# A change to a kernel

A Trainium2 kernel in raw Bass. Each change is traced through the code before it is run; then its result is given, and at the end why.

## The inputs

From the reference program:

~~~python
D_MODEL = 1024
BATCH = 1
SEQ = 512
DEPTH = 1
MEM_LEN = 256
CONV_WIDTH = D_MODEL // 2
CONV_K = 3
ATT_HEADS = 8
HEAD_DIM = 64
ATT_WIDTH = ATT_HEADS * HEAD_DIM
KV_GROUPS = 2
Q_PER_KV = ATT_HEADS // KV_GROUPS
KV_WIDTH = KV_GROUPS * HEAD_DIM
MIX_WIDTH = CONV_WIDTH + ATT_WIDTH
CMP_BLOCK = 32
CMP_STRIDE = 16
CMP_HIDDEN = 256
SLC_BLOCK = 64
N_SELECT = 16
WINDOW = 512
Q_BLOCK = 128
ROPE_THETA = 10000.0
X_HEADS = 4
X_HEAD_DIM = D_MODEL // X_HEADS
D_FF = -(-8 * D_MODEL // (3 * 256)) * 256
EPS = 1e-6
FORCE = 1e4
W_IN_COLS = 3 * CONV_WIDTH + ATT_WIDTH + 6 * KV_WIDTH + 3 * ATT_HEADS
GRID_W = 64
MEM_TOKENS = 256
MLSTM_HEADS = 4
MLSTM_QK_DIM = 64
MLSTM_V_DIM = 128
MLSTM_CHUNK = 64
MLSTM_CONV = 5
NA_HEADS = 8
NA_HEAD_DIM = 32
NA_WIN_ROWS = 8
NA_WIN_COLS = 16
MEM_HEADS = 4
MEM_HEAD_DIM = 64
N_BRANCH = 3
D_FF_2 = 4 * D_MODEL
MLSTM_QK_W = MLSTM_HEADS * MLSTM_QK_DIM
MLSTM_V_W = MLSTM_HEADS * MLSTM_V_DIM
NA_W = NA_HEADS * NA_HEAD_DIM
def setup_inputs(seed=0):
    out = dict(first_inputs(seed))
    for name, value in second_inputs(seed + 1).items():
        if name != "x":
            out[name + "_2"] = value
    return out
def setup_inputs(seed=0):
    import zlib
    import numpy as np
    out = dict(_drawn_inputs(seed))
    spreads = {}
    factors = {'pe_kc': 4.69,
     'conv_b_2': 8.0,
     'b_igate_2': 40.398,
     'g_mlstm_2': 3.849,
     'g_na_q_2': 8.0,
     'g_na_k_2': 8.0,
     'rpb_2': 48.682,
     'g_mem_2': 8.0,
     'g_mem_q_2': 8.0,
     'g_mem_k_2': 8.0}
    for name, (base, spread) in spreads.items():
        noise = np.random.default_rng([zlib.crc32(name.encode()), seed]).standard_normal(out[name].shape)
        drawn = base * np.exp(spread * noise) if base else spread * noise
        out[name] = __import__('jax').numpy.asarray(drawn.astype(out[name].dtype))
    for name, factor in factors.items():
        out[name] = (out[name] * factor).astype(out[name].dtype)
    return out
~~~

## The kernel

This version passes the check below. Parts that the changes do not touch are left out, as marked.

~~~python
from contextlib import ExitStack
import numpy as np
import concourse.bass as bass
from concourse import mybir
F32 = mybir.dt.float32
F32R = mybir.dt.float32r
I32 = mybir.dt.int32
ALU = mybir.AluOpType
ACT = mybir.ActivationFunctionType
X = mybir.AxisListType.X
P = 128
D, S, MEM = 1024, 512, 256
KT, ST, MT = D // P, S // P, MEM // P
EPS = 1e-6
HD = 64
GROUPS, PER_GROUP = 2, 4
# ... lines 17 to 28 left out
NH, ND = 8, 32
# ... lines 30 to 37 left out
ATT_ORDER = (0, 3, 1, 2)
# ... lines 39 to 54 left out
    def __init__(self, group, srcs, kts, cols, split=True):
        self.group, self.srcs, self.kts, self.cols, self.split = group, srcs, kts, cols, split
        self.tiles = []
class Group:
    def __init__(self, name, mode, readers):
        self.name, self.mode, self.readers = name, mode, readers
        self.chunks, self.tiles = [], []
class Plan:
    def __init__(self):
        self.groups, self.chunks, self.tiles = {}, [], []
        self.bank_owner = {}
        self.banks, self.turn = (0, 1, 2, 3), 0
        self.rank = {"A": 0, "V": 0, "H": 0, "X": 0, "N": 0}
    def use(self, *banks):
        self.banks, self.turn = banks, 0
    def tile(self, g):
        n = len(self.tiles)
        bank = self.banks[self.turn % len(self.banks)]
        self.turn += 1
        before = self.bank_owner.get(bank)
        ranks = {}
        for r in g.readers:
            self.rank[r] += 1
            ranks[r] = self.rank[r]
        self.tiles.append((bank, before, ranks))
        self.bank_owner[bank] = n
# ... lines 81 to 86 left out
    def group(self, name, mode, readers):
        g = self.groups[name] = Group(name, mode, readers)
        return g
    def columns(self, name, w, cols, readers="A", banks=None):
        g = self.group(name, "T", readers)
        for i, c0 in enumerate(cols):
            if banks and i in banks:
                self.use(*banks[i])
            c = Chunk(g, [(0, 8, 0, 256, w[:, c0:c0 + 256])], list(range(8)), 256)
            for m in range(2):
                c.tiles.append((self.tile(g), True, True, m, list(range(8))))
            self.chunk(g, c)
    def rows(self, name, w, c0, halves, ntok, readers="A", k0=0, kts=8):
        g = self.group(name, "N", readers)
        for half in range(halves):
            tiles = [self.tile(g) for _ in range(ntok)]
            ks = list(range(kts))
            parts = [ks[i:i + 4] for i in range(0, kts, 4)]
            for i, part in enumerate(parts):
                r0 = (k0 + part[0]) * P
                src = w[r0:r0 + len(part) * P, c0 + 512 * half:c0 + 512 * half + 512]
                c = Chunk(g, [(0, len(part), 0, 512, src)], part, 512)
                for j, n in enumerate(tiles):
                    c.tiles.append((n, i == 0, i == len(parts) - 1, j, part))
                self.chunk(g, c)
def make_plan(a):
    p = Plan()
    w_in = a["w_in"]
    p.rows("q", w_in, 1536, 1, 4)
    p.rows("kv", w_in, 2304, 1, 4)
    p.columns("kcvc", w_in, [2048], readers="V")
    g = p.group("gates", "G", "A")
# ... lines 119 to 121 left out
    for name in ("kc", "vc"):
        g = p.group("cmp_" + name, "C", "A")
# ... lines 124 to 129 left out
    p.use(0, 1)
    p.columns("bg", w_in, [0, 256])
    p.columns("cg", w_in, [512, 768])
    p.columns("xin", w_in, [1024, 1280], readers="V")
    p.columns("kx", a["w_kv_x"], [0, 256, 512, 768])
    p.use(0, 1, 2, 3)
    p.rows("out", a["w_out"], 0, 2, 4, readers="V")
    p.use(0, 1)
    p.rows("vx", a["w_kv_x"], 1024, 2, 2, readers="X")
    p.columns("qx", a["w_q_x"], [0, 256, 512, 768])
    p.use(0, 1, 6, 7)
    p.rows("ox", a["w_o_x"], 0, 2, 4, readers="V")
    p.use(0, 1, 2, 3)
    for s, (k0, n) in enumerate(FF_PARTS):
        g = p.group(f"gu{s}", "T", "A")
        for k in range(k0, k0 + n):
            c = Chunk(g, [(0, 8, 0, 128, a["w_gate_up"][:, k * P:(k + 1) * P]),
                          (0, 8, 128, 256, a["w_gate_up"][:, FF1 + k * P:FF1 + (k + 1) * P])],
                      list(range(8)), 256)
            g.readers = "A"
            c.tiles.append((p.tile(g), True, True, 0, list(range(8))))
            g.readers = "H"
            c.tiles.append((p.tile(g), True, True, 1, list(range(8))))
            p.chunk(g, c)
        if s == 1:
            p.rows("memkv", a["w_mem_kv_2"], 0, 1, 2)
        p.rows(f"down{s}", a["w_down"], 0, 2, 4, k0=k0, kts=n, readers="A" if s == 0 else "V")
    w2 = a["w_in_2"]
    g = p.group("if", "I", "A")
# ... lines 159 to 162 left out
    p.rows("v2", w2, 512, 1, 4)
    p.rows("o2", w2, 1024, 1, 4)
    p.rows("naqk", w2, 1552, 1, 4, readers="N")
    p.rows("navq", w2, 2064, 1, 4)
    p.use(0, 1)
    p.columns("gate2", w2, [2576 + b * D + cp * 256 for cp in range(4) for b in range(3)],
              banks={8: (3,), 9: (2,), 10: (0, 1)})
    p.use(0, 1, 2, 3)
    for cp in range(4):
        g = p.group(f"proj2_{cp}", "T", "V")
# ... lines 173 to 179 left out
    p.rows("out2", a["w_out_2"], 0, 2, 4, readers="V")
# ... lines 181 to 186 left out
        c.before = None
# ... lines 188 to 199 left out
    def tell(self, ins, sem, n=1):
        self.mark(ins, sem, n)
        self.eng.wait_ge(sem, self.count[sem.name])
# ... lines 203 to 211 left out
    for phase, ntok, banks, kt0, gain in (
            ("x", ST, 2, 0, None), ("mem", MT, 2, 0, COL["norm_mem"]),
            ("att", ST, 1, 4, COL["norm_attn_out"]), ("hx", ST, 2, 0, None),
            ("hf", ST, 2, 0, None), ("mem2", MT, 2, 0, COL["g_mem_2"]),
            ("h2", ST, 2, 0, None), ("hm", ST, 1, 0, None),
            ("hna", ST, 1, 4, None), ("h4", ST, 2, 0, None)):
# ... lines 218 to 223 left out
def program(nc, a, out):
    plan = make_plan(a)
    G = plan.groups
    NT = norm_tiles()
    ntile = {(t[0], t[1]): i for i, t in enumerate(NT)}
# ... lines 229 to 235 left out
    with ExitStack() as ctx:
        def sb(name, shape, dt=F32):
            return ctx.enter_context(nc.sbuf_tensor(name, shape, dt))
        def sem(name):
            return ctx.enter_context(nc.semaphore(name))
        xTh, xTl = sb("xT_high", [P, KT, S], F32R), sb("xT_low", [P, KT, S], F32R)
# ... lines 242 to 297 left out
        vbd = at("vbd", o + 2560, [P, GROUPS, 4, HD])
        scb = at("scb", o + 4608, [P, 8, NCMP])
        pc = at("pc", o + 5632, [P, 2, 8, 32])
        pcT = at("pcT", o + 7680, [P, 2, P])
# ... lines 302 to 325 left out
        memkv = at("memkv", 38976, [P, MT, S])
        hsum = at("hsum", 43072, [P, ST, S])
        hna = at("hna", 51264, [P, ST, NH * ND])
        gate_rows = at("gate_rows", 43072, [36, 6, S])
        mem_nat2 = at("mem_nat2", 61440, [P, MT, D])
# ... lines 331 to 333 left out
        memkv_early = at("memkv_early", 57344, [P, MT, S])
# ... lines 335 to 354 left out
        neg_max = share2[0:36, 512:1024]
        gates_row = qbuf[0:24, 1, :]
        hid_nat = [qbuf[0:GROUPS * NCMP, 0, CHID * i:CHID * i + CHID] for i in range(2)]
        bank = [ctx.enter_context(nc.psum_tensor(f"bank{i}", [P, S], F32)) for i in range(8)]
# ... lines 359 to 364 stand in the diff
        v_dram = nc.dram_tensor("window_values", [S, NH * ND], F32, kind="Internal").ap()
        inner_dram = nc.dram_tensor("inner_bias", [NWIN, NH * ROFF, 2 * NWIN], F32, kind="Internal").ap()
        edge_dram = nc.dram_tensor("edge_bias", [2, ROWS, NH * ROFF, NWIN], F32, kind="Internal").ap()
        rpb_pad = nc.dram_tensor("rpb_pad", [1, 64 + NH * ROFF * COFF + 64], F32, kind="Internal").ap()
# ... lines 369 to 371 left out
        dense_done, dense_a, dense_v = sem("dense_done"), sem("dense_evac_act"), sem("dense_evac_dve")
# ... lines 373 to 381 left out
        rms_done, xn_ready, tr_done = sem("rms_done"), sem("xn_ready"), sem("tr_done")
        q_ready, hi_done, lo_done, h_ready = sem("q_ready"), sem("hi_done"), sem("lo_done"), sem("h_ready")
# ... lines 384 to 393 left out
        c_scores, c_shift, c_exp, c_tr, c_trin, c_out, c_used = (
            sem("c_scores"), sem("c_shifted"), sem("c_exp"), sem("c_tr"), sem("c_tr_in"), sem("c_out"), sem("c_used"))
# ... lines 396 to 424 left out
        def evacuated(eng, n):
            for r, rank in plan.tiles[n][2].items():
                eng.wait_ge({"A": dense_a, "V": dense_v, "H": hid_q, "X": vx_taken, "N": n_in}[r], rank)
# ... lines 428 to 490 left out
        def _(sp):
# ... lines 492 to 528 left out
            def late_mem():
                sp.wait_ge(c_used, ST)
                sp.dma_start(mem_nat[:, :, :], a["mem"].rearrange("(j p) d -> p j d", p=P)).then_inc(mem_in, 16)
# ... lines 532 to 550 left out
            def gate_bias_loads():
                sp.wait_ge(s_taken, 4 * ST * PER_GROUP)
# ... lines 553 to 581 left out
            for c in plan.chunks:
# ... lines 583 to 604 left out
                for k0, k1, c0, c1, src in c.srcs:
                    width = c.cols if c.group.mode != "I" else 16
                    dst = slot[:, 0:len(c.kts) * width].rearrange("p (k n) -> p k n", n=width)
# ... lines 608 to 632 left out
        def _(pool):
# ... lines 634 to 652 left out
            def low_parts(upto):
                while done[0] < len(splits) and splits[done[0]].n <= upto:
# ... lines 655 to 665 left out
                    low, full, high = split_slot(c, wl), split_slot(c, raw), split_slot(c, wh).bitcast(F32)
# ... lines 667 to 768 left out
            src = TB[NT[ntile["hna", qt]][3] % 2][:, 0:2 * P].rearrange("p (k t) -> p k t", k=2)
# ... lines 770 to 776 left out
        def _(act):
            own = Own(act, act_chain)
            done = [0]
            def high(upto):
                while done[0] < len(splits) and splits[done[0]].n <= upto:
                    r = done[0]
                    c = splits[r]
                    done[0] += 1
                    act.wait_ge(raw_in[c.n % RAW], loaded[c.n])
                    if c.before is not None:
                        used(act, c.before)
                    if c.group.name == "vx" and c.home is not None:
                        act.wait_ge(pv_done, 2 * ST * PER_GROUP)
                    if c.group.name == "gu0" and c.home is not None:
                        act.wait_ge(x_out, 2 * XH)
                    if c.group.name == "up0" and c.home is not None:
                        group_used(act, "proj2_3")
                    if c.group.mode == "I":
                        act.wait_ge(spread_zero, 1)
                    top, full = split_slot(c, wh), split_slot(c, raw)
                    if c.n in first_rank:
                        own.mark(act.copy(top[:, 0:LOW], full[:, 0:LOW]), wh_first)
                        top, full = top[:, LOW:], full[:, LOW:]
                    own.tell(act.copy(top, full), wh_done)
# ... lines 801 to 807 left out
            def hi(i):
                if NT[i][0] in FREE:
                    group_used(act, FREE[NT[i][0]])
                for b in range(NT[i][2]):
                    r = NT[i][3] + b
# ... lines 813 to 819 stand in the diff
            def hi_grid(qt):
                act.wait_ge(tr_done, NT[ntile["hna", qt]][3] + 1)
                parts = turned_grid(qt, 0)
                for dst, src in parts[:-1]:
                    own.link(act.copy(dst, src))
                dst, src = parts[-1]
                own.tell(act.copy(dst, src), hi_done)
            def evac(group, write, between=None):
                g = G[group]
                for c in g.chunks:
                    high(c.n + 1)
                    for n, first, last, m, ks in c.tiles:
                        if last and "A" in plan.tiles[n][2]:
# ... lines 833 to 843 left out
            high(0)
            hi(ntile["x", 0])
            stat(("x", 1), h[:, 1, :], D)
            stat(("x", 2), h[:, 2, :], D)
            hi(ntile["x", 1])
            stat(("x", 3), h[:, 3, :], D)
            high(1)
            hi(ntile["x", 2])
            hi(ntile["x", 3])
# ... lines 853 to 936 left out
                    hi(ntile["mem", s - MEM_STEP - 1])
# ... lines 938 to 943 left out
            high(G["out"].chunks[1].n)
            act.wait_ge(o_taken, 2 * ST)
            stat(("att", ATT_ORDER[3]), yatt[:, ATT_ORDER[3], :], 512)
            for j in ATT_ORDER:
                hi(ntile["att", j])
            def post_halves(group, yname, hname, src_ready, following, later=None):
                g = G[group]
                summed = yname == "yf"
                def square(t, acc):
                    half, j = t // 4, t % 4
                    cs = slice(512 * half, 512 * half + 512)
                    n = g.tiles[t]
                    if summed and half == 0:
                        evacuated(act, n)
# ... lines 958 to 962 left out
                for c in g.chunks[:2]:
                    high(c.n + 1)
# ... lines 965 to 968 left out
                high(g.chunks[2].n + 1)
                own.link(act.activation(rms[:, 63:64], eps_col[:, 0:1], ACT.Sqrt))
                high(g.chunks[3].n + 1)
                for j in range(ST):
                    i = STATS.index((yname, j))
                    if j == ST - 1:
                        high(following.n + 1)
# ... lines 976 to 984 stand in the diff
            def residual_stat(hname, j, src_ready):
                act.wait_ge(h_ready, src_ready + j + 1)
                stat((hname, j), h[:, j, :], D)
            def vx_out(j):
                g = G["vx"]
                high(g.chunks[j].n + 1)
                if j % 2:
                    for t in (j - 1, j):
                        n = g.tiles[t]
                        act.wait_ge(dense_done, n + 1)
                        own.tell(act.copy(vx[:, t % 2, 512 * (t // 2):512 * (t // 2) + 512], tile_bank(n)[:, :]),
                                 vx_taken)
            post_halves("out", "yo", "hx", 0, G["vx"].chunks[0], G["vx"].chunks[2])
# ... lines 998 to 1000 left out
            def x_high(hd):
                for dt in range(2):
                    act.wait_ge(x_out, 2 * hd + dt + 1)
                    own.tell(act.copy(oxTh[:, 2 * hd + dt, :], bank[2 + dt][:, :]), x_hi)
            def x_pt(hd):
# ... lines 1006 to 1008 left out
                own.tell(act.copy(xprobT[:, 0, :], TB[0][:, :]), x_pta)
            for it in range(XH * ST):
# ... lines 1011 to 1013 left out
                own.tell(act.activation(xprob[:, it % 2, :], SB[it % 2][:, 0:MEM], ACT.Exp,
                                        bias=small[:, it % 2:it % 2 + 1],
                                        accum_out=small[:, 2 + it % 2:3 + it % 2]), x_exp)
                pieces_out(head_pieces(it))
                if it % 4 == 0 and it:
# ... lines 1019 to 1024 stand in the diff
            ht = 0
            for s in range(3):
                for c in G[f"gu{s}"].chunks:
                    high(c.n + 1)
# ... lines 1029 to 1034 left out
                    if s and c is G[f"gu{s}"].chunks[0]:
                        group_used(act, f"down{s - 1}")
                    own.tell(act.copy(hidh[:, HID_SLOT[ht], :], qbuf[:, ht % 2, :]), hid_hi)
                    ht += 1
                if s == 0:
                    act.wait_ge(mem2_in, 16)
                    stat(("mem2", 0), mem_nat2[:, 0, :], D)
                    stat(("mem2", 1), mem_nat2[:, 1, :], D)
                    evac("down0", lambda t, src: own.tell(
                        act.copy(ynat[:, t % 4, 512 * (t // 4):512 * (t // 4) + 512], src[:, :]), dense_a))
                    hi(ntile["mem2", 0])
                    hi(ntile["mem2", 1])
                elif s == 1:
                    evac("memkv", lambda t, src: own.tell(act.copy(memkv_early[:, t, :], src[:, :]), dense_a))
                    evac("down1", None)
                else:
                    post_halves("down2", "yf", "h2", 8, G["if"].chunks[0])
            own.link(act.copy(memkv[:, 0, :], memkv_early[:, 0, :]))
            own.tell(act.copy(memkv[:, 1, :], memkv_early[:, 1, :]), memkv_moved)
            def if_out(t, src):
                own.link(act.copy(gate_rows[:, 0, :], src[0:36, :]))
                own.tell(act.copy(gate_rows[:, 1, :], src[64:100, :]), dense_a)
            evac("if", if_out)
            act.wait_ge(b2_const, 1)
            evac("qk2", lambda t, src: own.tell(act.copy(qkc[:, t, 2:S + 2], src[:, :]), dense_a))
# ... lines 1060 to 1194 left out
                hi(ntile["hm", j])
# ... lines 1196 to 1235 left out
                    hi(ntile["h4", j - 1])
            hi(ntile["h4", 3])
            for s in range(4):
                for c in G[f"up{s}"].chunks:
                    high(c.n + 1)
                    for n, *_ in c.tiles:
# ... lines 1242 to 1248 left out
                        own.tell(act.copy(hidh[:, (ht - 22) % 8, :], qbuf[:, ht % 2, :]), hid_hi)
                        ht += 1
                for c in G[f"dn{s}"].chunks:
                    high(c.n + 1)
        @block.vector
        def _(dve):
            own = Own(dve, dve_chain)
            def xn(phase, j, width):
                i = ntile[phase, j]
                k = STATS.index((phase, j))
                dve.wait_ge(rms_done, k + 1)
                own.link(dve.reciprocal(rms[:, k:k + 1], rms[:, k:k + 1]))
                if i >= 2:
                    dve.wait_ge(tr_done, NT[i - 2][3] + NT[i - 2][2])
                if phase == "x":
                    dve.wait_ge(vec_tr, 1)
                    for b in range(2):
                        cs = slice(S * b, S * b + S)
                        ins = dve.scalar_tensor_tensor(out=stage[:, i % 2, cs], in0=h[:, j, cs], scalar=rms[:, k:k + 1],
                                                       in1=SB[b][:, :], op0=ALU.mult, op1=ALU.mult)
                        own.tell(ins, xn_ready) if b else own.link(ins)
                    return
                if phase in NATURAL:
                    dve.wait_ge(gnat_in, 16 * (NATURAL.index(phase) + 1))
                    own.tell(dve.scalar_tensor_tensor(out=stage[:, i % 2, :], in0=h[:, j, :], scalar=rms[:, k:k + 1],
                                                      in1=gnat[phase == "h4"][:, :], op0=ALU.mult, op1=ALU.mult),
                             xn_ready)
                    return
                dst = mem_nat[:, j, :] if phase == "mem" else stage[:, i % 2, 0:width]
                own.tell(dve.tensor_scalar(dst, SOURCES[phase][:, j, :], rms[:, k:k + 1], None, ALU.mult), xn_ready)
            def lows(phase, j):
                i = ntile[phase, j]
                for b in range(NT[i][2]):
                    r = NT[i][3] + b
# ... lines 1283 to 1289 stand in the diff
                first, gain = NT[i][3], NT[i][5]
                for b in range(NT[i][2]):
# ... lines 1292 to 1298 stand in the diff
                    else:
                        gv = gcol[:, gain + 4 * b:gain + 4 * b + n]
                        own.tell(dve.tensor_tensor(q, src, bc(gv[:, :, None], [P, n, P]), ALU.mult), q_ready)
                if between:
                    between()
                for b in range(NT[i][2]):
                    r = first + b
                    dst, n = turned(i, b, 1)
                    top, _ = turned(i, b, 0)
                    dve.wait_ge(hi_done, r + 1)
                    q = qbuf[:, r % 2, 0:n * P].rearrange("p (k t) -> p k t", k=n)
                    own.tell(dve.tensor_tensor(dst, q, top.bitcast(F32), ALU.subtract), lo_done)
# ... lines 1311 to 1314 left out
            xn("x", 0, D)
            lows("x", 0)
            xn("x", 1, D)
            xn("x", 2, D)
            lows("x", 1)
            xn("x", 3, D)
            lows("x", 2)
            lows("x", 3)
            dve.wait_ge(vec_tr, 2)
            own.link(dve.tensor_copy(gcol[:, 0:NCOL], SB[0][:, 0:NCOL]))
            own.link(dve.tensor_copy(peT[:, :, :], SB[0][:, P:P + 2 * CMP].rearrange("p (i c) -> p i c", i=2)))
# ... lines 1326 to 1361 left out
            def rope_k(j):
                evacuated(dve, G["kv"].tiles[j])
                dve.wait_ge(rot_tr, 4 + j - 1)
                for br in range(2):
                    src = kvn[:, j, 256 * br:256 * br + P].rearrange("p (g d) -> p g d", g=GROUPS)
                    dst = qrot[:, j % 2, br * P:br * P + P].rearrange("p (g d) -> p g d", g=GROUPS)
# ... lines 1368 to 1371 left out
            def rot_copy(r):
                dve.wait_ge(rot_tr, r + 1)
                n = 4 if r < 4 else 2
                dst = qT if r < 4 else kT
# ... lines 1376 to 1445 left out
            for c in range(ST):
# ... lines 1447 to 1463 left out
                if c:
                    dve.wait_ge(c_out, c)
                own.tell(dve.tensor_copy(pcT[:, :, :], TB[0][:, 0:2 * P].rearrange("p (g q) -> p g q", g=2)), c_trin)
                dve.wait_ge(c_out, c + 1)
# ... lines 1468 to 1513 left out
            first, second, third, last = ATT_ORDER
# ... lines 1515 to 1518 left out
            xn("att", second, 512)
            ql("att", first)
            xn("att", third, 512)
            ql("att", second)
            xn("att", last, 512)
            ql("att", third)
            ql("att", last)
            def post_halves(group, yname, hname, gains, squared):
# ... lines 1527 to 1550 left out
                for t in range(ST):
                    take(t)
                for t in range(ST):
                    scale(t)
# ... lines 1555 to 1563 stand in the diff
                for it in range(items):
                    c = it % 2
                    dve.wait_ge(scores, it + 1)
                    if it >= 2:
                        dve.wait_ge(exp_, it - 1)
                    own.tell(dve.tensor_reduce(small[:, c:c + 1], SB[c][:, 0:MEM], X, ALU.max, negate=True), mx)
# ... lines 1570 to 1579 left out
            def copy_t(hd, tr, pts, outs, probT_):
# ... lines 1581 to 1584 left out
                own.tell(dve.tensor_copy(probT_[:, 1, :], TB[1][:, :]), pts)
            def x_low(hd):
                for dt in range(2):
                    dve.wait_ge(x_hi, 2 * hd + dt + 1)
                    own.tell(dve.tensor_tensor(oxTl[:, 2 * hd + dt, :], bank[2 + dt][:, :],
# ... lines 1590 to 1592 left out
            post_halves("ox", "yx", "hf", 2, 8)
# ... lines 1594 to 1599 left out
            for s in range(3):
# ... lines 1601 to 1614 left out
                for t in range(8 if s == 1 else 0):
                    if t == 0:
                        evacuated(dve, G["down0"].tiles[7])
                    half, j = t // 4, t % 4
# ... lines 1619 to 1681 left out
            def head_norm(i):
                src, heads, d = head_source(i)
                v = lambda z: z.rearrange("p (h d) -> p h d", h=heads)
                dst = stage[:, i % 2, S:S + heads * d]
# ... lines 1686 to 1691 left out
            def head_copy(i):
                dve.wait_ge(n_tr, i + 1)
                t = HEADS[i]
                dst, j, n = (naT, t, 4) if t < 4 else (qmT, t - 4, 2) if t < 8 else (kmT, t - 8, 2)
# ... lines 1696 to 1795 left out
            for g in range(NH * ST // 2 + 1):
# ... lines 1797 to 1808 left out
                if g >= 1 and (g - 1) % 2 == 1:
# ... lines 1810 to 1814 left out
                    own.tell(dve.tensor_copy(nprobT[:, 1, 0:w], TB[1][:, 0:w]), a_ptv)
                if g == 10:
                    dve.wait_ge(a_out, 8)
                    own.tell(dve.tensor_copy(hraw, bank[2][:, :]), a_half)
# ... lines 1819 to 1834 left out
            for half, o in enumerate((hraw, bank[3][:, :])):
                r = small[:, 32 + 16 * half:48 + 16 * half]
                ins = dve.tensor_tensor(
                    hna[:, :, 4 * ND * half:4 * ND * half + 4 * ND].rearrange("p q (h d) -> p q h d", h=4),
# ... lines 1839 to 1850 stand in the diff
                for (dst, src), (top, _) in parts[:-1]:
                    own.link(dve.tensor_tensor(dst, src, top.bitcast(F32), ALU.subtract))
                (dst, src), (top, _) = parts[-1]
                own.tell(dve.tensor_tensor(dst, src, top.bitcast(F32), ALU.subtract), lo_done)
# ... lines 1855 to 1860 left out
            for cp in range(4):
                for m in range(2):
                    dve.wait_ge(gate_ready, 2 * cp + m + 1)
                    gate = [g[:, k, :] for g, b0, b1 in sg(2 * cp + m) for k in range(b1 - b0)]
                    for b in range(3):
                        src = tile_in(f"proj2_{cp}", 3 * m + b)
                        dst = qbuf[:, m, :] if b == 0 else stage[:, 0, (b - 1) * S:b * S]
                        own.tell(dve.tensor_tensor(dst, gate[b], src[:, :], ALU.mult), dense_v)
# ... lines 1869 to 1873 left out
            def onto_h(name, t):
                half, j = t // 4, t % 4
                src = tile_in(name, t)
                y = h[:, j, 512 * half:512 * half + 512]
                own.tell(dve.tensor_tensor(y, y, src[:, :], ALU.add), dense_v)
            for t in range(4):
# ... lines 1880 to 1888 stand in the diff
                    evacuated(dve, n)
                    own.tell(dve.tensor_tensor(qbuf[:, ht % 2, :], silu[:, ht % 2, :], silu[:, ht % 2, :], ALU.mult),
                             hid_q)
                    hid_low()
# ... lines 1893 to 1896 left out
        def _(pe):
            def keep_warm(n, unused):
                for _ in range(n):
                    pe.matmul(unused[:, 0:P], ident[:, :], ident[:, :], start=True, stop=True)
            def transpose_blocks(dst, src, n, width=P):
                for b in range(n):
                    mm = pe.transpose(dst[:, b * P:b * P + P], src[:, b * width:(b + 1) * width], ident[:, :])
                return mm
            def turn(phase, j):
                i = ntile[phase, j]
                pe.wait_ge(xn_ready, i + 1)
                for b in range(NT[i][2]):
# ... lines 1909 to 1915 stand in the diff
                        else:
                            pe.wait_ge(q_ready, last[6] + r - 2 - last[3] + 1)
# ... lines 1918 to 1924 stand in the diff
                return pe.matmul(ps, al, bh, start=False, stop=last)
            def by_token(name, xh, xl, phase, first=0, low=None, base=0, onto=None):
                c = G[name].chunks
                for i in (0, 1):
                    if low:
                        pe.wait_ge(low, base + c[i].kts[-1] + 1)
                    for k in range(first if i == 0 else 0, ST):
                        product(c[i], k, xh, xl)
                last_half(c, xh, xl, phase, onto)
            def last_half(c, xh, xl, phase, onto=None):
                def add_row(j):
                    t = G[onto].tiles[ST + j]
                    evacuated(pe, t)
                    pe.matmul(tile_bank(c[3].tiles[j][0])[:, :], ident[:, :], ynat[:, j, S:D], start=False, stop=False)
                def rest(j):
                    product(c[3], j, xh, xl, between=(lambda: add_row(j)) if onto else None)
                product(c[2], 0, xh, xl)
                product(c[2], 1, xh, xl)
                rest(0)
                rest(1)
                product(c[2], 2, xh, xl)
                rest(2)
# ... lines 1947 to 1953 stand in the diff
                lag = 1 if phase == "hf" else 0
# ... lines 1955 to 1962 stand in the diff
                for c, k in tiles:
                    product(c, k, xTh, xTl, part=(S // 2, S))
            def dense(name, xh, xl, ntok=S, low=None, base=0, skip=0):
                for c in G[name].chunks[skip:]:
                    if low:
                        pe.wait_ge(low, base + c.kts[-1] + 1)
                    for k in range(len(c.tiles)):
                        product(c, k, xh, xl, ntok)
# ... lines 1971 to 1976 left out
            def product(c, k_tile, xh, xl, ntok=S, piece=None, part=None, between=None):
                if True:
# ... lines 1979 to 1981 left out
                    elif k_tile == 0 and not piece:
                        pe.wait_ge(raw_in[c.n % RAW], loaded[c.n])
                    if c.split:
                        width = len(c.kts) * c.cols
                        th, tl = homes[c.home] if c.home is not None else (wh[:, c.turn, :], wl[:, c.turn, :])
                        ch = th[:, 0:width].rearrange("p (k n) -> p k n", k=len(c.kts))
                        cl = tl[:, 0:width].rearrange("p (k n) -> p k n", k=len(c.kts))
                    else:
                        craw = raw[:, c.n % RAW, :].rearrange("p (i n) -> p i n", n=CHID)
                    for n, first, last, m, ks in c.tiles[k_tile:k_tile + 1]:
                        t0, t1 = part or (0, ntok)
                        if first and not piece and not t0 and plan.tiles[n][1] is not None:
                            evacuated(pe, plan.tiles[n][1])
# ... lines 1995 to 2048 left out
            def turned_ready(phase, ntok):
                t = [t for t in NT if t[0] == phase][ntok - 1]
                pe.wait_ge(lo_done, t[3] + t[2])
# ... lines 2052 to 2062 left out
            def vectors():
                pe.wait_ge(rows_in_s, 16 * (len(VECS) + 2 * GROUPS))
# ... lines 2065 to 2079 left out
            def turn_rot(r):
# ... lines 2081 to 2083 left out
                transpose_blocks(TB[r % 2], qrot[:, r % 2, :], 4 if r < 4 else 2).then_inc(rot_tr, 1)
# ... lines 2085 to 2094 left out
            product(last, 0, fk, None)
            turn_rot(6), turn_rot(7)
            evacuated(pe, G["gates"].tiles[0])
# ... lines 2098 to 2101 left out
            def turn_hidden(i):
                evacuated(pe, G[("cmp_kc", "cmp_vc")[i]].tiles[0])
                for m in range(2):
                    mm = pe.transpose(hidT[i][:, m, :], hid_nat[i][:, m * P:(m + 1) * P],
                                      ident[0:GROUPS * NCMP, 0:GROUPS * NCMP])
                mm.then_inc(cmp_turned, 1)
            evacuated(pe, G["kcvc"].tiles[1])
            first, last = G["cmp_vc"].chunks
            product(first, 0, fv, None)
            turn_hidden(0)
            product(last, 0, fv, None)
# ... lines 2113 to 2115 left out
            for g in range(GROUPS):
                for m in range(2):
                    pe.matmul(TB[0][0:NCMP, g * HD:(g + 1) * HD], hidk[:, m, g * NCMP:(g + 1) * NCMP], w2k[:, m, :],
                              start=m == 0, stop=m == 1)
            turn_hidden(1)
            keep_warm(3, bank[3])
            pe.wait_ge(cmp_kv_in, 2)
            for g in range(GROUPS):
                for m in range(2):
                    mm = pe.matmul(TB[1][:, g * HD:(g + 1) * HD], hidv[:, m, g, :, :].rearrange("p r j -> p (r j)"),
                                   w2v[:, m, :], start=m == 0, stop=m == 1)
            mm.then_inc(cmp_kv, 1)
            keep_warm(10, bank[3])
            pe.wait_ge(kc_rot, 1)
# ... lines 2130 to 2135 stand in the diff
                for t in range(PER_GROUP):
                    for g in range(GROUPS):
                        ps = slice(HD * g, HD * g + HD)
                        o = t * NCMP
                        mm = pe.matmul(SB[g][:, o:o + NCMP], qT[ps, t, c * P:(c + 1) * P], kcT[ps, 0:NCMP],
# ... lines 2141 to 2146 stand in the diff
                    pe.wait_ge(c_trin, c)
                for g in range(GROUPS):
# ... lines 2149 to 2162 stand in the diff
                    n = (qt + 1) * P
                    if s:
                        pe.wait_ge(s_taken, 2 * s)
                    for g in range(GROUPS):
# ... lines 2167 to 2172 stand in the diff
                if 1 <= s <= len(ITEMS):
                    i = s - 1
                    k = ITEMS[i][0] + 1
                    for g, evac_sem in ((0, pt_a), (1, pt_v)):
                        pe.wait_ge(s_exp, 2 * i + g + 1)
                        if g == 1 and s in (8, 9):
                            pe.wait_ge(o_taken, 1)
                            keep_warm(15 - s, bank[2])
                        if i:
                            pe.wait_ge(evac_sem, i)
                        transpose_blocks(TB[g], prob[:, i % 2, g, :], k).then_inc(pt_done, 1)
                if s >= 2:
                    i = s - 2
                    qt, br, t = ITEMS[i]
# ... lines 2187 to 2192 stand in the diff
                            pe.wait_ge(conv_q, 4)
                    for g in range(GROUPS):
                        o = (PER_GROUP * g + t) * HD
                        for k in range(qt + 1):
                            for qs in HALVES:
                                mm = pe.matmul(bank[2 + br][qs, o:o + HD], probT[:, i % 2, g, k, qs],
# ... lines 2199 to 2201 left out
                if s == SUM_STEP:
                    pe.wait_ge(s_taken, 2 * s + 2)
                    keep_warm(5, SB[0])
                    pe.wait_ge(conv_sq, 4)
                    pe.wait_ge(o_taken, 2)
                    for j in range(ST):
                        for ct in range(4):
                            for qs in QUARTERS:
                                o = (ct % 2) * S + j * P + qs.start
                                mm = pe.matmul(bank[3][qs, j:j + 1], stage[:, ct // 2, o:o + 32], ones[:, 0:1],
                                               start=ct == 0, stop=ct == 3)
                    mm.then_inc(conv_ss, 1)
                if s == SUM_STEP + 1:
                    pe.wait_ge(conv_rms, 1)
                    pe.wait_ge(conv_inv, 1)
                    pe.matmul(bank[3][:, :], ones[:, :], cdiag[:, :, :], start=True, stop=True).then_inc(conv_bc, 1)
                if MEM_STEP <= s < MEM_STEP + 2:
                    turn("mem", s - MEM_STEP)
            pe.wait_ge(conv_lo, 4)
            c = G["out"].chunks
            for k in range(ST):
                if k >= 2:
                    pe.wait_ge(o_taken, 2 * ST - 3 + k)
                product(c[0], k, xTh, xTl)
                turn("att", ATT_ORDER[k])
            for k in range(ST):
                row = NT[ntile["att", k]]
                pe.wait_ge(lo_done, row[3] + row[2])
# ... lines 2230 to 2240 left out
            for it in range(XH * ST + 2):
                if it < XH * ST:
# ... lines 2243 to 2252 left out
                    if it in (12, 14):
                        if it == 12:
                            pe.wait_ge(x_lo, 4)
                        product(G["ox"].chunks[0], (it - 12) // 2, oxTh, oxTl)
                if 1 <= it <= XH * ST:
                    i = it - 1
                    hd, qt = i // ST, i % ST
                    if it == XH * ST:
                        pe.wait_ge(x_exp, it - 1)
                        product(G["ox"].chunks[0], 2, oxTh, oxTl)
# ... lines 2263 to 2266 left out
                    for k in range(2):
                        mm = pe.transpose(TB[k][:, qt * P:(qt + 1) * P], xprob[:, i % 2, k * P:(k + 1) * P], ident[:, :])
                    mm.then_inc(x_tr, 1)
                if it % 4 == 1 and it > 1:
                    hd = it // 4 - 1
                    if hd == XH - 1:
                        pe.wait_ge(x_exp, XH * ST)
                        keep_warm(3, SB[1])
                    pe.wait_ge(x_pta, hd + 1)
                    pe.wait_ge(x_ptv, hd + 1)
                    for dt in range(2):
                        if hd:
                            pe.wait_ge(x_lo, 2 * (hd - 1) + dt + 1)
                        for k in range(2):
                            o = hd * XD + dt * P
                            mm = pe.matmul(bank[2 + dt][:, :], vx[:, k, o:o + P], xprobT[:, k, :],
                                           start=k == 0, stop=k == 1)
                        mm.then_inc(x_out, 1)
            product(G["ox"].chunks[0], 3, oxTh, oxTl)
            pe.wait_ge(x_lo, 8)
            by_token("ox", oxTh, oxTl, "hf", first=ST)
# ... lines 2288 to 2294 stand in the diff
                if s < 2:
                    dense(f"down{s}", hidh, hidl, low=hid_lo, base=ht)
                else:
# ... lines 2298 to 2305 stand in the diff
            dense("o2", xTh, xTl)
            pe.wait_ge(gr_em, 1)
            for a_i, row in enumerate((0, 5)):
                for t in range(ST):
                    o = (a_i * ST + t) * 36
                    mm = pe.transpose(TB[0][:, o:o + 36], gate_rows[:, row, t * P:(t + 1) * P], ident[0:36, 0:36])
            mm.then_inc(gr_tr, 1)
            dense("naqk", xTh, xTl)
            def turn_heads(i):
# ... lines 2315 to 2319 left out
                transpose_blocks(TB[i % 2], stage[:, i % 2, S:2 * S], 4 if i < 4 else 2).then_inc(n_tr, 1)
            first, last = G["navq"].chunks
            for k in range(ST):
                turn_heads(k)
                product(first, k, xTh, xTl)
            turn_heads(4)
            product(last, 0, xTh, xTl)
            turn_heads(5)
            for k in range(1, ST):
                product(last, k, xTh, xTl)
# ... lines 2330 to 2336 left out
            for n in G["navq"].tiles:
                evacuated(pe, n)
# ... lines 2339 to 2344 left out
            def mem_turn(a):
                pe.wait_ge(m_norm, a + 1)
                transpose_blocks(mturn, mprob[:, a % 2, :], MT).then_inc(m_tr, 1)
# ... lines 2348 to 2448 left out
            for g in range(pairs + 2):
# ... lines 2450 to 2457 left out
                if 1 <= g <= pairs:
# ... lines 2459 to 2463 left out
                    transpose_blocks(TB[i % 2], nprob[:, i % 2, :], w // P).then_inc(a_tr, 1)
# ... lines 2465 to 2519 left out
~~~

## The check

Each version is built for the chip and then run in the instruction-level simulator with its race detector on. The run must end, and the outputs must be finite and agree with the reference within bounds. A version can fail by a data race, a semaphore race, a deadlock, NaN or inf, wrong values, a read of memory that it has not written, or a refusal by the build. The simulator fills memory that was never written with NaN and refuses most reads of bytes that still belong to an earlier tile.

## Change 1, to the kernel above

~~~diff
--- before.py
+++ after.py
@@ -359,6 +359,12 @@
         TB, SB = (bank[4], bank[5]), (bank[6], bank[7])
         QB = (bank[6], bank[7], bank[0], bank[1])
         hidT = [t[:, 0:2 * 64].rearrange("p (m j) -> p m j", m=2)[:, :, 0:GROUPS * NCMP] for t in SB]
+        WIDE = ("hx", "hf", "h2", "h4")
+        def turn_bank(i, b):
+            phase, j = NT[i][0], NT[i][1]
+            if phase in WIDE:
+                return (TB, SB)[j % 2][b]
+            return (bank if phase == "mem" else TB)[(NT[i][3] + b) % 2]
         mscore, mturn = TB[1][:, 0:MEM], TB[1][:, MEM:2 * MEM]
         mout = [bank[2][:, 2 * (LV + 1):2 * (LV + 1) + P], bank[3][:, 2 * (LV + 1):2 * (LV + 1) + P]]
         gate_dram = nc.dram_tensor("gate_dram", [8, 3, P, S], F32, kind="Internal").ap()
@@ -813,7 +819,7 @@
                     dst, n = turned(i, b, 0)
                     if NT[i][0] in DIRECT:
                         act.wait_ge(tr_done, r + 1)
-                        own.tell(act.copy(dst, TB[r % 2][:, 0:n * P].rearrange("p (k t) -> p k t", k=n)), hi_done)
+                        own.tell(act.copy(dst, turn_bank(i, b)[:, 0:n * P].rearrange("p (k t) -> p k t", k=n)), hi_done)
                         continue
                     act.wait_ge(q_ready, NT[i][6] + b + 1)
                     own.tell(act.copy(dst, qbuf[:, r % 2, 0:n * P].rearrange("p (k t) -> p k t", k=n)), hi_done)
@@ -976,9 +982,11 @@
                     square(4 + j, rms[:, i:i + 1])
                     own.tell(act.activation(rms[:, i:i + 1], rms[:, i:i + 1], ACT.Sqrt, bias=rms[:, 56 + j:57 + j],
                                             scale=1.0 / D), rms_done)
-                    if j:
+                    if j == 2:
+                        hi(ntile[hname, 1])
+                    residual_stat(hname, j, src_ready)
+                    if j % 2:
                         hi(ntile[hname, j - 1])
-                    residual_stat(hname, j, src_ready)
                 if later:
                     high(later.n)
                 hi(ntile[hname, 3])
@@ -1019,6 +1027,7 @@
                     x_pt(it // 4 - 1)
                 if it % 4 == 2 and it > 4:
                     x_high(it // 4 - 1)
+            high(G["ox"].chunks[1].n)
             x_pt(XH - 1)
             x_high(XH - 1)
             post_halves("ox", "yx", "hf", 4, G["gu0"].chunks[0])
@@ -1283,7 +1292,7 @@
                     dst, n = turned(i, b, 1)
                     top, _ = turned(i, b, 0)
                     dve.wait_ge(hi_done, r + 1)
-                    own.tell(dve.tensor_tensor(dst, TB[r % 2][:, 0:n * P].rearrange("p (k t) -> p k t", k=n),
+                    own.tell(dve.tensor_tensor(dst, turn_bank(i, b)[:, 0:n * P].rearrange("p (k t) -> p k t", k=n),
                                                top.bitcast(F32), ALU.subtract), lo_done)
             def ql(phase, j, between=None):
                 i = ntile[phase, j]
@@ -1292,7 +1301,7 @@
                     r = first + b
                     _, n = turned(i, b, 1)
                     dve.wait_ge(tr_done, r + 1)
-                    src = (bank if phase == "mem" else TB)[r % 2][:, 0:n * P].rearrange("p (k t) -> p k t", k=n)
+                    src = turn_bank(i, b)[:, 0:n * P].rearrange("p (k t) -> p k t", k=n)
                     q = qbuf[:, r % 2, 0:n * P].rearrange("p (k t) -> p k t", k=n)
                     if gain is None:
                         own.tell(dve.tensor_copy(q, src), q_ready)
@@ -1555,9 +1564,11 @@
                 for j in range(ST):
                     scale_last(j)
                     residual(j)
-                    if j:
+                    if j == 2:
+                        lows(hname, 1)
+                    xn(hname, j, D)
+                    if j % 2:
                         lows(hname, j - 1)
-                    xn(hname, j, D)
                 lows(hname, 3)
             post_halves("out", "yo", "hx", 1, 0)
             def attention(scores, mx, exp_, normed, tr, pts, outs, prob_, probT_, items, final):
@@ -1839,12 +1850,12 @@
                     o.rearrange("p (q h d) -> p q h d", q=ST, h=4),
                     bc(r.rearrange("p (q h) -> p q h", q=ST)[:, :, :, None], [P, ST, 4, ND]), ALU.mult)
                 own.tell(ins, xn_ready, ST) if half else own.link(ins)
+            for j in range(ST):
+                lows("hm", j)
             for t in range(2):
                 dve.wait_ge(m_hi, t + 1)
                 own.tell(dve.tensor_tensor(hmTl[:, 6 + t, :], qmT[:, t, :], hmTh[:, 6 + t, :].bitcast(F32),
                                            ALU.subtract), m_lo)
-            for j in range(ST):
-                lows("hm", j)
             for j in range(ST):
                 dve.wait_ge(hi_done, NT[ntile["hna", j]][3] + 1)
                 parts = list(zip(turned_grid(j, 1), turned_grid(j, 0)))
@@ -1880,9 +1891,11 @@
                 onto_h("out2", t)
             for j in range(ST):
                 onto_h("out2", 4 + j)
-                if j:
+                if j == 2:
+                    lows("h4", 1)
+                xn("h4", j, D)
+                if j % 2:
                     lows("h4", j - 1)
-                xn("h4", j, D)
             lows("h4", 3)
             for s in range(4):
                 for n in G[f"up{s}"].tiles:
@@ -1909,7 +1922,13 @@
                     r = NT[i][3] + b
                     if phase == "mem" and j == 0:
                         evacuated(pe, G["xin"].tiles[2 + b])
-                    if r >= 2:
+                    if phase == "hf" and j == 1:
+                        evacuated(pe, G["ox"].tiles[2 + b])
+                    if phase in WIDE and j >= 2:
+                        pe.wait_ge(lo_done, r - 3)
+                    elif phase in WIDE and j == 1:
+                        pass
+                    elif r >= 2:
                         last = next(t for t in NT if t[3] <= r - 2 < t[3] + t[2])
                         if last[0] in DIRECT:
                             pe.wait_ge(lo_done, r - 1)
@@ -1918,7 +1937,7 @@
                     src = mem_nat[:, j, 512 * b:512 * b + 512] if phase == "mem" else \
                         hna[:, j, :] if phase == "hna" else hsum[:, j, :] if phase == "hm" else \
                         stage[:, i % 2, 512 * b:512 * b + 512]
-                    transpose_blocks((bank if phase == "mem" else TB)[r % 2], src, 2 if phase == "hna" else 4).then_inc(tr_done, 1)
+                    transpose_blocks(turn_bank(i, b), src, 2 if phase == "hna" else 4).then_inc(tr_done, 1)
             def three(ps, ah, al, bh, bl, first, last):
                 pe.matmul(ps, ah, bh, start=first, stop=False)
                 pe.matmul(ps, ah, bl, start=False, stop=False)
@@ -1947,7 +1966,7 @@
                 turn(phase, 0)
                 product(c[2], 3, xh, xl)
                 if phase != "h4":
-                    keep_warm(4, bank[2] if phase == "hf" else SB[0])
+                    keep_warm(2, bank[2] if phase == "hf" else SB[0])
                 turn(phase, 1)
                 rest(3)
             def first_tiles(tiles, phase):
@@ -1955,8 +1974,6 @@
                 turned_ready(phase, 2)
                 for i, (c, k) in enumerate(tiles):
                     product(c, k, xTh, xTl, part=(0, S // 2))
-                    if phase == "hf" and i == 2:
-                        keep_warm(4, bank[3])
                     if 0 <= i - lag < 2:
                         turn(phase, 2 + i - lag)
                 low_all(phase)
@@ -2130,6 +2147,14 @@
             pe.transpose(TB[0][:, 0:NCMP], kcr[0:NCMP, :], ident[0:NCMP, 0:NCMP]).then_inc(kc_tr, 1)
             pe.wait_ge(kcT_ready, 1)
             pe.wait_ge(cmp_kv_in, 6)
+            def compressed_values(c):
+                pe.wait_ge(c_trin, c + 1)
+                if c:
+                    pe.wait_ge(c_used, c)
+                for g in range(GROUPS):
+                    mm = pe.matmul(bank[3][:, g * 256:(g + 1) * 256], pcT[:, g, :],
+                                   vbd[:, g, :, :].rearrange("p r d -> p (r d)"), start=True, stop=True)
+                mm.then_inc(c_out, 1)
             for c in range(ST):
                 if c:
                     pe.wait_ge(c_shift, c)
@@ -2141,6 +2166,8 @@
                                        start=True, stop=True)
                         if t == PER_GROUP - 1:
                             mm.then_inc(c_scores, 1)
+                if c:
+                    compressed_values(c - 1)
                 x_pieces(cmp_pieces(c))
                 pe.wait_ge(c_exp, c + 1)
                 if c:
@@ -2149,14 +2176,6 @@
                     mm = pe.transpose(TB[0][:, g * P:(g + 1) * P],
                                       pc[:, c % 2, 4 * g:4 * g + 4, :].rearrange("p h j -> p (h j)"), ident[:, :])
                 mm.then_inc(c_tr, 1)
-                pe.wait_ge(c_trin, c + 1)
-                if c:
-                    pe.wait_ge(c_used, c)
-                for g in range(GROUPS):
-                    mm = pe.matmul(bank[3][:, g * 256:(g + 1) * 256], pcT[:, g, :],
-                                   vbd[:, g, :, :].rearrange("p r d -> p (r d)"), start=True, stop=True)
-                mm.then_inc(c_out, 1)
-            pe.wait_ge(c_used, ST)
             for s in range(STEPS):
                 if s < len(ITEMS):
                     qt, br, t = ITEMS[s]
@@ -2167,6 +2186,8 @@
                         ps = slice(HD * g, HD * g + HD)
                         pe.matmul(SB[g][:, 0:n], qT[ps, t, qt * P:(qt + 1) * P], kT[ps, br, 0:n],
                                   start=True, stop=True).then_inc(s_done, 1)
+                if s == 0:
+                    compressed_values(ST - 1)
                 if s == KX_STEP:
                     low_all("mem")
                 x_pieces(item_pieces(s))
@@ -2187,6 +2208,8 @@
                     pe.wait_ge(pt_a, i + 1)
                     pe.wait_ge(pt_v, i + 1)
                     ph = i // PER_GROUP
+                    if i == PER_GROUP:
+                        pe.wait_ge(c_used, ST)
                     if i % PER_GROUP == 0 and ph >= 2:
                         pe.wait_ge(o_taken, ph - 1)
                         if s == SUM_STEP + 4:
@@ -2288,7 +2311,12 @@
             first_tiles([(c, k) for c in G["gu0"].chunks[:2] for k in range(2)], "hf")
             ht = 0
             for s in range(3):
-                dense(f"gu{s}", xTh, xTl, skip=0 if s else 2)
+                if s == 1:
+                    c = G["gu1"].chunks[0]
+                    product(c, 0, xTh, xTl)
+                    turn("mem2", 1)
+                    product(c, 1, xTh, xTl)
+                dense(f"gu{s}", xTh, xTl, skip=(2, 1, 0)[s])
                 if s == 1:
                     low_all("mem2")
                     dense("memkv", mem2Th, mem2Tl)
@@ -2298,8 +2326,7 @@
                     by_token("down2", hidh, hidl, "h2", low=hid_lo, base=ht, onto="down1")
                 ht += len(G[f"gu{s}"].chunks)
                 if s == 0:
-                    for j in range(MT):
-                        turn("mem2", j)
+                    turn("mem2", 0)
             first_tiles([(G["if"].chunks[0], 0)] + [(G["qk2"].chunks[0], k) for k in range(2)], "h2")
             dense("qk2", xTh, xTl, skip=1)
             dense("v2", xTh, xTl)
~~~

### Trace

1. The diff, in order.
 - `turn_bank`: phases hx, hf, h2 and h4 turn into TB (banks 4, 5) for even j and SB (banks 6, 7) for odd j.
 - `hi`, `lows`, `ql` read through `turn_bank`.
 - ACT and DVE `post_halves`: `hi`/`lows` of rows 0 to 2 are reordered.
 - ACT: an added `high(G["ox"].chunks[1].n)` before the last `x_pt`.
 - DVE: `lows("hm")` moves ahead of the `m_lo` pair; the h4 loop is reordered.
 - PE `turn`: new waits, and none for a WIDE j of 1 except hf's `evacuated(pe, G["ox"].tiles[2 + b])`.
 - `keep_warm` is cut to 2, and a bank 3 `keep_warm` is removed.
 - `compressed_values(c)` (bank 3, pcT, `c_out`) is delayed by one trip; `c_used` moves to item 4.
 - `turn("mem2", 1)` moves into gu1.

2. Compressed attention. In trip c=1, PE waits `c_shift` 1, writes SB scores, then `compressed_values(0)` waits `c_trin` 1 and raises `c_out` to 1. DVE trip 0 waits for `c_out` 1 after its pcT copy. Can that block PE? PE needs `c_shift` 1 and `c_trin` 1 for this, and `c_trin` 1 is raised before the DVE wait. The shift's line is left out, but PE waits `c_exp` 1 before the transpose that feeds the copy, so nothing printed closes a cycle. For c=3, the values are formed at s == 0 after `c_trin` 4. TB[0] is next written at s = 1, after that wait. At s = 0, SB is rewritten without `c_shift` 4, but `c_exp` 4 has been waited for, and the exponentials follow the shift by the semaphore names; the deciding DVE lines are left out.

3. Does removing `pe.wait_ge(c_used, ST)` expose bank 3? The branch output goes to `bank[2 + br]`, and `if i == PER_GROUP: pe.wait_ge(c_used, ST)` guards item 4. Items 0 to 3 would have to be br 0; the ITEMS order is left out, though the per-phase `o_taken` counts agree with that.

4. WIDE reuse for j ≥ 2. Take a phase whose first r is R. Tile j=2, b=0 has r = R+4 and waits `lo_done` ≥ R+1. The earlier tenant of TB[0] is j=0, b=0, with row R, whose low raises `lo_done` to R+1. For j=3, b=1, r = R+7 waits R+4, and row R+3 (j=1, b=1) is the tenant of SB[1]. The low follows `hi_done`, so ACT's read is finished too. These counts close.

5. Post-halves order for deadlock. ACT at j=1 does the row 1 stat, then `hi(0)`; at j=2 it does `square(6)`, `hi(1)`, then the row 2 stat. DVE at j=1 does `xn(1)` then `lows(0)`; at j=2 it does `scale_last(2)`, `residual(2)`, `lows(1)`, `xn(2)`. PE issues `rest(2)`, `turn 0`, `product(c[2],3)`, `turn 1`, `rest(3)`. Tile 6 is finished by `rest(2)` before any turn, so `square(6)` and `scale_last(2)` can run. `turn 1` needs only `xn(1)` and, for hf, the `evacuated` wait on ox tiles 2 and 3, which the first half's products do not depend on. `turn 2` comes after `rest(3)`, in `first_tiles`. No cycle.

6. What lives in SB when j=1 turns? For hx, "out" was planned under `p.use(0, 1, 2, 3)`, so banks 6 and 7 hold only consumed attention scores and, in bank 6, the unread output of `keep_warm`. For h2, down2 also uses banks 0 to 3, and hf's row 3 was lowered long before. For hf, the plan says `p.use(0, 1, 6, 7)` then `p.rows("ox", a["w_o_x"], 0, 2, 4, readers="V")`. `use` resets `turn` to 0 and `tile` takes `self.banks[self.turn % len(self.banks)]`. Half 0 makes tiles 0 to 3 in banks 0, 1, 6, 7, and half 1 makes tiles 4 to 7 again in banks 0, 1, 6, 7. So ox tile 2 and ox tile 6 share bank 6, and ox tiles 3 and 7 share bank 7.

7. Does the new hf wait cover tiles 6 and 7? `evacuated(pe, G["ox"].tiles[2 + b])` waits for `dense_v` at the rank of tile 2 or 3. That was already waited for when `product(c[2], 2)` and `product(c[2], 3)` began tiles 6 and 7, through `evacuated(pe, plan.tiles[n][1])`. It adds nothing about the second half.

8. Run `last_half` for hf by hand. `product(c[2], 2)` and `rest(2)` complete tile 6 in bank 6. `turn("hf", 0)` writes banks 4 and 5. `product(c[2], 3)` puts the first four K slices of tile 7 into bank 7. `keep_warm(2, bank[2])` is harmless. Then `turn("hf", 1)` waits `xn_ready` for row 1 and transposes four blocks into `SB[0]` = bank 6 and four into `SB[1]` = bank 7.

9. Could `xn_ready` for row 1 imply that tile 6 was read? On DVE the loop is `scale_last(j)`, `residual(j)`, ..., `xn(hname, j, D)`. `xn("hf", 1)` is issued in trip 1; `scale_last(2)`, the second-half work of row 2, comes in trip 2. The body of `scale_last` is left out, but the loop before it takes and scales only `range(ST)`, and ACT's printed `square(4 + j, ...)` reads tile 4+j at j=2, after row 1's stat. Row 1's `rms_done` needs only `residual_stat(.., 1)`, which precedes `square(6)`. So nothing orders ACT's read of bank 6 before PE's transposes into bank 6. The Trainium skill's PSUM page also makes two engines in one bank and quadrant at once a collision.

10. Bank 7 is worse in value: the transposes overwrite the partial sum of tile 7 (512 columns, all partitions), after which `rest(3)` continues with the second chunk, whose `first` is False. Tile 7 is then wrong on every schedule. The same overlap means that `rest(3)`, issued straight after `turn 1`, writes bank 7 while ACT's `hi(1)` and DVE's `lows(1)` read `SB[1]` for row 1. `rest(3)` has no wait on `lo_done`, so that pair is unordered too.

11. Remaining places. mem2: `evac("down0")` runs `high` up to gu1's first chunk, so `product(c, 0)` before `turn("mem2", 1)` can proceed while ACT sits in `hi`. `high(ox.chunks[1].n)` only brings forward a copy that `post_halves` made first anyway; its slot's earlier user is left out. For the hm reorder, each `lows` waits its own `hi_done` count, and no printed line makes ACT's hm copies need `m_lo`.

12. Weighing: ox tiles 6 and 7 of the second half lie in banks 6 and 7, where hf row 1 is now turned, with a wait naming the wrong half. Unordered accesses by PE against ACT and DVE are certain there, and the race detector should meet them during the run, before any output comparison could show the spoilt tile 7. The forecast is a data race in PSUM.

Verdict before the run: it fails with a data race (chance of passing: 4 in 100).

### Result

The version failed with a data race.

~~~text
PsumBankConflict: PSUM bank conflict (core 0): PE WRITE(bank6) and the earlier Activation READ(bank6) both use PSUM bank 6, partitions 0-31, and nothing orders them: the earlier instruction is Activation instruction #338 and engine PE is only synchronized with Activation instructions through #335.
Prior Instruction I-2918 : ACT Activation wait:S[dense_done]>=60 out=[dt.bfloat16@junk_set:[[1024, 128], [1, 512]], dt.float32@rms_set+22:[[64, 128], [1, 1]]] in=[dt.float32@bank6_set:[[512, 128], [1, 512]], 0, 1, 0] func=ActivationFunctionType.Square  update:S[y_squared]++1
Current Instruction I-10894 :  PE Matmult wait:S[dense_evac_dve]>=17 out=[dt.float32@bank6_set:[[512, 128], [1, 128]]] in=[dt.float32@ident_set:[[128, 128], [1, 128]], dt.float32@stage_set+1024:[[2048, 128], [1, 128]]] start_tensor_calc=True stop_tensor_calc=True is_transpose=True tile_size=(128, 128) tile_position=(0, 0) 
~~~

## Trying a fix

Steps 6 to 10 found this. PE's transpose for hf row 1 waits `dense_evac_dve` 17, ox tile 2's rank, while Activation #338, after `dense_done` 60, squares ox tile 6 in bank 6. Tiles 6 and 7 need banks 2 and 3; hf's `keep_warm` must leave bank 2.

~~~diff
--- before.py
+++ after.py
@@ -138,5 +138,5 @@
     p.rows("vx", a["w_kv_x"], 1024, 2, 2, readers="X")
     p.columns("qx", a["w_q_x"], [0, 256, 512, 768])
-    p.use(0, 1, 6, 7)
+    p.use(0, 1, 6, 7, 0, 1, 2, 3)
     p.rows("ox", a["w_o_x"], 0, 2, 4, readers="V")
     p.use(0, 1, 2, 3)
@@ -1967,5 +1967,5 @@
                 product(c[2], 3, xh, xl)
                 if phase != "h4":
-                    keep_warm(2, bank[2] if phase == "hf" else SB[0])
+                    keep_warm(2, SB[0])
                 turn(phase, 1)
                 rest(3)
~~~

Ox tiles 6 and 7 move to banks 2 and 3, free after `x_lo` 8, so the wait on tiles 2 and 3 covers what banks 6 and 7 hold. `keep_warm` follows `xn_ready` of row 0, likely after all first-half takes. The tiles of gu0 in banks 2 and 3 now wait for ox tiles 6 and 7, which DVE releases without needing them. The left-out readers and the h4 and hm reorderings, not yet reached, remain the risk. Chance of passing: 77 in 100.

The patched version passed the check.

The run confirms the patch in the simulator; the patched version was not run on a chip. It cures the fault: banks 6 and 7 then hold ox tiles 2 and 3, which the new wait names. It gives up no part of the change, but ties gu0's second chunk to the release of ox tiles 6 and 7. That the first-half takes precede `keep_warm` in `SB[0]` was a guess at left-out lines. Neither hunk was tested alone.

## Why change 1 failed

The rule is the message's: two engines' accesses to one PSUM bank and partitions must be ordered. A wait on a bank's earlier tenant does not order the later one. Before the change hf's rows were turned into `TB`, banks 4 and 5, where the plan places no ox tile.

A chip would be harmed. By the code the transposes overwrite tile 7's partial sum in bank 7, and the Trainium skill's PSUM page says colliding readers mostly get wrong data.

The trace in hindsight. The forecast was right. Step 1 is inexact on the `post_halves` order: the calls for rows 0 and 2 move behind the next row's stat or `xn`, while those for row 1 keep their place. Step 9 decided it, on the bank count of step 6 and the wrong-half wait of step 7. The second fault, step 10's overwrite of tile 7 with `rest(3)` running against the readers of `SB[1]`, was not reached by the first run; the patched version lacks it, since tile 7 is then in bank 3. Steps 2, 3, 9 and 11 leaned in part on left-out lines: the DVE shift, the ITEMS order, `scale_last`'s body and the weight slot's earlier user. The patched version keeps the edits of steps 2, 3 and 11, and its pass found no fault in them in the simulator. Step 9's doubt is settled for ACT by the message, since nothing orders its read of bank 6 before PE's write.

To carry over. When a transpose is moved to other PSUM banks, list every tile the plan places in those banks up to that point in PE's order, and check that the latest tenant's accesses are ordered before the transpose, by the added wait or by another one, and that no tile there is still being summed.
